# A change to a kernel

A Trainium2 kernel in Tile. Each change is traced through the code before it is run; then its result is given, and at the end why.

## The inputs

From the reference program:

~~~python
D_MODEL = 1024
BATCH = 1
SEQ = 1024
DEPTH = 1
CHUNK = 64
W_LRU = D_MODEL
LRU_HEADS = 16
LRU_HEAD_DIM = W_LRU // LRU_HEADS
CONV_WIDTH = 4
LRU_C = 8.0
W_POOL = D_MODEL
POOL_WINDOWS = (2, 4, 8, 16)
POOL_GROUPS = len(POOL_WINDOWS)
POOL_GROUP_DIM = W_POOL // POOL_GROUPS
LN_EPS = 1e-5
DEEPNORM_ALPHA = (2.0 * DEPTH) ** 0.25
DEEPNORM_BETA = (8.0 * DEPTH) ** -0.25
IN_WIDTH = 2 * W_LRU + 2 * W_POOL + 2 * D_MODEL
kernel_name = "hybrid_rglru_multiscale_pool_gated"
_drawn_inputs = setup_inputs
def setup_inputs(seed: int = 0) -> dict:
    key = jax.random.key(seed)
    ks = jax.random.split(key, 20)
    f32 = jnp.float32
    x = jax.random.normal(ks[0], (BATCH, SEQ, D_MODEL), f32)
    w_in = jax.random.normal(ks[1], (DEPTH, D_MODEL, IN_WIDTH), f32) * D_MODEL ** -0.5
    b_in = 0.01 * jax.random.normal(ks[2], (DEPTH, IN_WIDTH), f32)
    conv_w = jax.random.normal(ks[3], (DEPTH, CONV_WIDTH, W_LRU), f32) * CONV_WIDTH ** -0.5
    conv_b = 0.01 * jax.random.normal(ks[4], (DEPTH, W_LRU), f32)
    w_rgate = jax.random.normal(ks[5], (DEPTH, LRU_HEADS, LRU_HEAD_DIM, LRU_HEAD_DIM), f32) * LRU_HEAD_DIM ** -0.5
    b_rgate = 0.01 * jax.random.normal(ks[6], (DEPTH, W_LRU), f32)
    w_igate = jax.random.normal(ks[7], (DEPTH, LRU_HEADS, LRU_HEAD_DIM, LRU_HEAD_DIM), f32) * LRU_HEAD_DIM ** -0.5
    b_igate = 0.01 * jax.random.normal(ks[8], (DEPTH, W_LRU), f32)
    a_c = jax.random.uniform(ks[9], (DEPTH, W_LRU), f32, 0.9, 0.999)
    sig = a_c ** (1.0 / LRU_C)
    lru_lambda = jnp.log(sig) - jnp.log1p(-sig)
    w_pool = jax.random.normal(ks[10], (DEPTH, POOL_GROUPS, POOL_GROUP_DIM, POOL_GROUP_DIM), f32) * POOL_GROUP_DIM ** -0.5
    b_pool = 0.01 * jax.random.normal(ks[11], (DEPTH, W_POOL), f32)
    pool_scale = 1.0 + 0.1 * jax.random.normal(ks[12], (DEPTH, W_POOL), f32)
    w_proj_a = jax.random.normal(ks[13], (DEPTH, W_LRU, D_MODEL), f32) * (W_LRU ** -0.5 * DEEPNORM_BETA)
    w_proj_b = jax.random.normal(ks[14], (DEPTH, W_POOL, D_MODEL), f32) * (W_POOL ** -0.5 * DEEPNORM_BETA)
    w_out = jax.random.normal(ks[15], (DEPTH, D_MODEL, D_MODEL), f32) * (D_MODEL ** -0.5 * DEEPNORM_BETA)
    b_out = 0.01 * jax.random.normal(ks[16], (DEPTH, D_MODEL), f32)
    ln_gain = 1.0 + 0.02 * jax.random.normal(ks[17], (DEPTH, D_MODEL), f32)
    ln_bias = 0.02 * jax.random.normal(ks[18], (DEPTH, D_MODEL), f32)
    return {"x": x, "w_in": w_in, "b_in": b_in, "conv_w": conv_w, "conv_b": conv_b,
            "w_rgate": w_rgate, "b_rgate": b_rgate, "w_igate": w_igate, "b_igate": b_igate,
            "lru_lambda": lru_lambda, "w_pool": w_pool, "b_pool": b_pool, "pool_scale": pool_scale,
            "w_proj_a": w_proj_a, "w_proj_b": w_proj_b, "w_out": w_out, "b_out": b_out,
            "ln_gain": ln_gain, "ln_bias": ln_bias}
def setup_inputs(seed=0):
    import zlib
    import numpy as np
    out = dict(_drawn_inputs(seed))
    spreads = {}
    factors = {'b_in': 8.0,
     'conv_b': 8.0,
     'w_rgate': 2.686,
     'b_rgate': 200.0,
     'b_igate': 200.0,
     'b_pool': 8.0,
     'pool_scale': 6.966,
     'b_out': 6.838,
     'ln_gain': 23.812,
     'ln_bias': 24.028}
    for name, (base, spread) in spreads.items():
        noise = np.random.default_rng([zlib.crc32(name.encode()), seed]).standard_normal(out[name].shape)
        drawn = base * np.exp(spread * noise) if base else spread * noise
        out[name] = __import__('jax').numpy.asarray(drawn.astype(out[name].dtype))
    for name, factor in factors.items():
        out[name] = (out[name] * factor).astype(out[name].dtype)
    return out
~~~

## The kernel

This version passes the check below.

~~~python
from contextlib import ExitStack
import concourse.bass as bass
import concourse.tile as tile
from concourse import mybir
from concourse._compat import with_exitstack
F32 = mybir.dt.float32
F32R = mybir.dt.float32r
AF = mybir.ActivationFunctionType
ALU = mybir.AluOpType
P = 128
S = 1024
D = 1024
NK = D // P
H = 512
ALPHA = 2.0 ** 0.25
LRU_C = 8.0
EPS = 1e-5
WINDOWS = (2, 4, 8, 16)
PAD = 16
WARM = 8
NW = 14
NWORK = 10
FIRST = 100000
AHEAD = 500
C_BIN = 0
C_CONVB = 48
C_CONVW = 56
C_BR = 88
C_BI = 96
C_LAM = 104
C_BP = 112
C_PS = 120
NPC = 128
@with_exitstack
def layer_kernel(ctx: ExitStack, tc: tile.TileContext, xq, x, w_in, par, wg, w_pool, wpa, wpb, w_out, rows, out):
    nc = tc.nc
    def pool(name, bufs, space=None):
        kw = {} if space is None else {"space": space}
        return ctx.enter_context(tc.tile_pool(name=name, bufs=bufs, **kw))
    const = pool("const", 1)
    xpool = pool("xpool", 28)
    wpool = pool("wpool", NW)
    kpool = pool("kpool", NWORK)
    epool = pool("epool", 4)
    gpool = pool("gpool", 2)
    psum = pool("psum", 8, bass.MemoryType.PSUM)
    dram = pool("dram", 8, bass.MemoryType.DRAM)
    def xt(name, dt=F32R, shape=(P, 2, H)):
        return xpool.tile(list(shape), dt, tag="x", name=name)
    def wt(name, dt=F32R, shape=(P, 2, H)):
        return wpool.tile(list(shape), dt, tag="w", name=name)
    def kt(name, dt=F32, w=S):
        return kpool.tile([P, w], dt, tag="k", name=name)
    def et(name):
        return epool.tile([P, H], F32, tag="e", name=name)
    def bank(name):
        return psum.tile([P, H], F32, tag="ps", name=name)
    def spill(name):
        return dram.tile([P, S], F32, tag=name, name=name)
    ctx.enter_context(tc.manual_schedule(engines={mybir.EngineType.PE}))
    HALF = [slice(0, H), slice(H, S)]
    V, A = nc.vector, nc.scalar
    par_sb = const.tile([P, NPC], F32, name="par_sb")
    def pcol(base, c):
        return par_sb[:, base + c:base + c + 1]
    def split(raw, hi, lo):
        A.copy(hi, raw)
        V.tensor_tensor(lo, raw, hi.bitcast(F32), ALU.subtract)
    def passes(ps, w, m, first, last):
        (wh, wl), (mh, ml) = w, m
        for i, (a, b) in enumerate(((wh, mh), (wh, ml), (wl, mh))):
            nc.tensor.matmul(ps, a, b, start=first and i == 0, stop=last and i == 2, skip_group_check=True)
    KQ = 4
    class Weights:
        def __init__(self, name, w1, w2):
            self.name, self.out, self.tiles = name, {}, {}
            self.ra, self.rb = wt(f"ra_{name}", F32), wt(f"rb_{name}", F32)
            nc.sync.dma_start(self.ra, w1)
            nc.sync.dma_start(self.rb, w2)
        def pair(self, tag, js):
            hi, lo = self.tiles[tag] = wt(f"{tag}h_{self.name}"), wt(f"{tag}l_{self.name}")
            for i, j in enumerate(js):
                self.out[j] = (hi[:, i, :], lo[:, i, :])
            return hi, lo
        def split(self, tag, raw, js):
            split(raw, *self.pair(tag, js))
        def sums67(self):
            ra, rb = self.ra, self.rb
            self.p23, self.p14 = wt(f"p23_{self.name}", F32), wt(f"p14_{self.name}", F32)
            V.tensor_tensor(self.p14[:, 0, :], rb[:, 0, :], rb[:, 1, :], ALU.add)
            V.tensor_tensor(self.p23[:, 0, :], self.p14[:, 0, :], ra[:, 0, :], ALU.add)
            V.tensor_tensor(self.p23[:, 1, :], ra[:, 0, :], rb[:, 0, :], ALU.add)
        def sum53(self):
            V.tensor_tensor(self.p14[:, 1, :], self.p23[:, 0, :], self.ra[:, 1, :], ALU.add)
        def split4(self):
            hl = wt(f"wd_{self.name}")
            split(self.rb[:, 1, :], hl[:, 0, :], hl[:, 1, :])
            self.out[4] = (hl[:, 0, :], hl[:, 1, :])
        def step(self, js):
            if js == "12":
                self.split("wa", self.ra, (1, 2))
            elif js == "67":
                self.sums67()
                self.split("wb", self.p23, (6, 7))
            elif js == "53":
                self.sum53()
                self.split("wc", self.p14, (5, 3))
            else:
                self.split4()
    def product(ps, w, X, j, first, last):
        for q in range(KQ):
            sl = slice(q * P, (q + 1) * P)
            passes(ps, (w[j][0][:, sl], w[j][1][:, sl]), X[j][q], first and q == 0, last and q == KQ - 1)
    class Group:
        def __init__(self, name, w, X, *takes):
            self.name, self.w, self.X, self.takes = name, w, X, takes
        def mul(self, ps, j, first, last):
            product(ps, self.w, self.X, j, first, last)
        def copied(self, n, ps):
            t = et(f"{n}_{self.name}")
            with tc.high_priority(offset=FIRST):
                A.copy(t, ps)
            return t
        def take(self, i, *args):
            with tc.high_priority(offset=FIRST):
                self.takes[i](*args)
        def m1(self):
            self.a = bank(f"a_{self.name}")
            self.mul(self.a, 1, True, False)
            self.t1 = self.copied("m1", self.a)
        def m2(self):
            e = bank(f"e_{self.name}")
            self.mul(e, 2, True, True)
            self.take(0, e, self.t1)
        def m6(self):
            self.mul(self.a, 6, False, False)
            self.u2 = self.copied("u2", self.a)
        def m7(self):
            self.c = bank(f"c_{self.name}")
            self.mul(self.c, 7, True, False)
            self.t7 = self.copied("m7", self.c)
        def m5(self):
            self.mul(self.a, 5, False, False)
            self.take(3, self.a, self.t7)
        def m4(self):
            self.mul(self.c, 4, False, True)
            self.take(2, self.c, self.u2)
        def m3(self):
            self.mul(self.a, 3, False, True)
            self.take(1, self.a)
        def sums(self, between):
            self.m7()
            between()
            self.a = bank(f"a_{self.name}")
            self.mul(self.a, 6, True, False)
            self.u2 = self.copied("u2", self.a)
            self.m4()
            self.m5()
        def rest1(self):
            b = bank(f"b_{self.name}")
            self.mul(b, 1, True, True)
            self.t1 = self.copied("m1", b)
            with tc.high_priority(offset=FIRST):
                self.takes[4](self.t1)
        def rest3(self):
            self.mul(self.a, 3, False, True)
            self.take(1, self.a, self.t1)
    XA, ZA, XB, ZB, GA, GB = (8 * i for i in range(6))
    order = [("G", 0)]
    for c in range(6):
        order += [("A", c), ("G", c + 1)]
    order += [("A", 6), ("G", 7), ("A", 7)] + [("B", c) for c in range(NK)]
    def blocks_of(kind, c):
        if kind == "A":
            return XA + c, ZA + c
        if kind == "B":
            return XB + c, ZB + c
        sec = GA if c < 4 else GB
        return sec + c % 4, sec + c % 4 + 4
    def weights_steps(i):
        kind, c = order[i]
        n1, n2 = blocks_of(kind, c)
        return Weights(f"{kind}{c}", w_in[n1], w_in[n2])
    def load_group(i):
        with tc.high_priority(offset=AHEAD):
            w = weights_steps(i)
            for js in ("67", "53", "4", "12") if i >= len(order) - 2 else ("12", "67", "4", "53"):
                w.step(js)
        return w.out
    gw = {}
    def load_g(c):
        raw = gpool.tile([P, P], F32, tag="gr", name=f"gr{c}")
        hi = gpool.tile([P, P], F32R, tag="gh", name=f"gh{c}")
        lo = gpool.tile([P, P], F32R, tag="gl", name=f"gl{c}")
        nc.sync.dma_start(raw, wg[c])
        split(raw, hi, lo)
        gw[c] = hi, lo
    HEAD = [slice(0, 64), slice(64, 128)]
    LO, HI = HEAD
    sc_a = const.tile([P, 8], F32, name="sc_a")
    sc_t = const.tile([P, 8], F32, name="sc_t")
    def both(t, m1):
        for sl in HALF:
            V.tensor_tensor(t[:, sl], t[:, sl], m1, ALU.add)
    ya_d = [None] * NK
    def a_outputs(c):
        xp, zt = kt(f"xp{c}", w=S + 3), kt(f"z{c}")
        V.memset(xp[:, 0:3], 0.0)
        def c11(ps, m1):
            V.scalar_tensor_tensor(xp[:, 3:3 + H], ps, pcol(C_BIN + XA, c), m1, ALU.add, ALU.add)
        def c12(ps, rest=None):
            if rest is None:
                A.activation(xp[:, 3 + H:], ps, AF.Identity, bias=pcol(C_BIN + XA, c))
            else:
                V.scalar_tensor_tensor(xp[:, 3 + H:], ps, pcol(C_BIN + XA, c), rest, ALU.add, ALU.add)
        def c21(ps, u2):
            V.tensor_tensor(zt[:, HALF[0]], ps, u2, ALU.add)
        def c22(ps, m7):
            V.tensor_tensor(zt[:, HALF[1]], ps, m7, ALU.add)
        def c2(m1):
            both(zt, m1)
        return (xp, zt), (c11, c12, c21, c22, c2)
    def a_front(c, xp, zt):
        xc = kt(f"xc{c}")
        V.tensor_scalar(xc, xp[:, 0:S], pcol(C_CONVW, 4 * c), pcol(C_CONVB, c), ALU.mult, ALU.add)
        for j in range(1, 4):
            V.scalar_tensor_tensor(xc, xp[:, j:j + S], pcol(C_CONVW, 4 * c + j), xc, ALU.mult, ALU.add)
        xh, xl = kt(f"xch{c}", F32R), kt(f"xcl{c}", F32R)
        split(xc, xh, xl)
        A.activation(zt, zt, AF.Silu, bias=pcol(C_BIN + ZA, c), scale=-1.0)
        return xc, xh, xl
    def a_gates(c, xc, xh, xl, sz):
        gh, gl = gw[c]
        if c + 1 < NK:
            load_g(c + 1)
        r, i = kt(f"r{c}"), kt(f"i{c}")
        for h in range(2):
            pg = [bank(f"ps_g{c}_{h}_{n}") for n in range(2)]
            for k, (w, m) in enumerate(((gh, xh), (gh, xl), (gl, xh))):
                for n in range(2):
                    nc.tensor.matmul(pg[n], w[HEAD[n], :], m[HEAD[n], HALF[h]], start=k == 0, stop=k == 2)
            for t, half, ps, s, cb in ((r, LO, pg[0], LO, C_BR), (r, HI, pg[1], HI, C_BR),
                                       (i, LO, pg[0], HI, C_BI), (i, HI, pg[1], LO, C_BI)):
                A.activation(t[half, HALF[h]], ps[s], AF.Sigmoid, bias=par_sb[s, cb + c:cb + c + 1])
        a = kt(f"a{c}")
        A.activation(a, r, AF.Exp, scale=sc_a[:, c:c + 1])
        t = r
        A.activation(t, r, AF.Tanh, scale=sc_t[:, c:c + 1])
        V.tensor_tensor(i, i, xc, ALU.mult)
        V.scalar_tensor_tensor(i, a, 1.0, i, ALU.add, ALU.mult)
        V.scalar_tensor_tensor(a, a, 1.0, t, ALU.add, ALU.mult)
        V.tensor_scalar(a, a, -1.0, 1.0, ALU.mult, ALU.add)
        A.activation(t, t, AF.Sqrt)
        V.tensor_tensor(i, i, t, ALU.mult)
        hs = t
        V.tensor_tensor_scan(hs, a, i, 0.0, ALU.mult, ALU.add)
        V.tensor_tensor(hs, hs, sz, ALU.mult)
        ya_d[c] = spill(f"ya{c}")
        nc.sync.dma_start(ya_d[c], hs)
    sg_d = {}
    def g_outputs(sec, d):
        t = [kt(f"sg{sec}_{d + 4 * i}") for i in range(2)]
        def done(i, h, src, scale):
            A.activation(t[i][:, HALF[h]], src, AF.Sigmoid, bias=pcol(C_BIN + sec, d + 4 * i), scale=scale)
        def c11(ps, m1):
            V.tensor_tensor(t[0][:, HALF[0]], ps, m1, ALU.add)
        def c12(ps, rest=None):
            if rest is not None:
                V.tensor_tensor(rest, ps, rest, ALU.add)
                ps = rest
            done(0, 1, ps, 1.0)
        def c21(ps, u2):
            V.tensor_tensor(t[1][:, HALF[0]], ps, u2, ALU.add)
        def c22(ps, m7):
            V.tensor_tensor(t[1][:, HALF[1]], ps, m7, ALU.add)
        def store(i):
            sg_d[sec, d + 4 * i] = spill(f"sg{sec}_{d + 4 * i}")
            nc.sync.dma_start(sg_d[sec, d + 4 * i], t[i])
        def finish():
            done(0, 0, t[0][:, HALF[0]], 1.0)
            store(0)
            A.activation(t[1], t[1], AF.Sigmoid, bias=pcol(C_BIN + sec, d + 4), scale=-1.0)
            store(1)
        def plain(i, ps):
            for h in range(2):
                done(i, h, ps[h], 1.0)
            store(i)
        def c2(m1):
            both(t[1], m1)
        finish.plain = plain
        return finish, (c11, c12, c21, c22, c2)
    rcnt = const.tile([P, PAD], F32, name="rcnt")
    for t in range(PAD):
        nc.gpsimd.memset(rcnt[:, t:t + 1], 1.0 / (t + 1))
    yb_d = [None] * NK
    mixed = [None] * NK
    szb = [None] * NK
    def b_outputs(c):
        xp, zt = kt(f"xbp{c}", w=S + PAD), kt(f"zb{c}")
        V.memset(xp[:, 0:PAD], 0.0)
        def c11(ps, m1):
            V.scalar_tensor_tensor(xp[:, PAD:PAD + H], ps, pcol(C_BIN + XB, c), m1, ALU.add, ALU.add)
        def c12(ps, rest=None):
            if rest is None:
                A.activation(xp[:, PAD + H:], ps, AF.Identity, bias=pcol(C_BIN + XB, c))
            else:
                V.scalar_tensor_tensor(xp[:, PAD + H:], ps, pcol(C_BIN + XB, c), rest, ALU.add, ALU.add)
        def c21(ps, u2):
            V.tensor_tensor(zt[:, HALF[0]], ps, u2, ALU.add)
        def c22(ps, m7):
            V.tensor_tensor(zt[:, HALF[1]], ps, m7, ALU.add)
        def c2(m1):
            both(zt, m1)
        return (xp, zt), (c11, c12, c21, c22, c2)
    def b_front(c, xp, zt):
        win = WINDOWS[c // 2]
        cur, step, lo = xp, 1, 0
        n = 0
        while step < win:
            nxt = kt(f"sum{n}_{c}", w=S + PAD)
            lo += step
            V.tensor_tensor(nxt[:, lo:], cur[:, lo:], cur[:, lo - step:S + PAD - step], ALU.add)
            cur, step, n = nxt, step * 2, n + 1
        m = cur[:, PAD:]
        e = win - 1
        V.tensor_tensor(m[:, 0:e], m[:, 0:e], rcnt[:, 0:e], ALU.mult)
        V.tensor_tensor(m[:, 0:e], m[:, 0:e], xp[:, PAD:PAD + e], ALU.subtract)
        V.scalar_tensor_tensor(m[:, e:], m[:, e:], 1.0 / win, xp[:, PAD + e:], ALU.mult, ALU.subtract)
        mh, ml = kt(f"mixh{c}", F32R), kt(f"mixl{c}", F32R)
        split(m, mh, ml)
        mixed[c] = (mh, ml)
        A.activation(zt, zt, AF.Silu, bias=pcol(C_BIN + ZB, c), scale=-1.0)
        szb[c] = zt
    wp = {}
    def load_wp(g):
        raw = epool.tile([P, 2, 2 * P], F32, tag="e", name=f"wpr{g}")
        hl = wt(f"wp{g}")
        nc.sync.dma_start(raw, w_pool[g].rearrange("(k p) d -> p k d", p=P))
        r2 = raw.rearrange("p k d -> p (k d)")
        split(r2, hl[:, 0, :], hl[:, 1, :])
        wp[g] = hl
    def b_pool(g):
        hl = wp[g]
        for m in range(2):
            c = 2 * g + m
            y = szb[c]
            for h in range(2):
                ps = bank(f"ps_pool{c}_{h}")
                for k in range(2):
                    sl = slice(k * 2 * P + m * P, k * 2 * P + (m + 1) * P)
                    mh, ml = mixed[2 * g + k]
                    passes(ps, (hl[:, 0, sl], hl[:, 1, sl]), (mh[:, HALF[h]], ml[:, HALF[h]]), k == 0, k == 1)
                V.scalar_tensor_tensor(y[:, HALF[h]], ps, pcol(C_BP, c), y[:, HALF[h]], ALU.add, ALU.mult)
            A.mul(y, y, pcol(C_PS, c))
            yb_d[c] = spill(f"yb{c}")
            nc.sync.dma_start(yb_d[c], y)
    begin = ctx.enter_context(ExitStack())
    begin.enter_context(tc.manual_schedule(engines={mybir.EngineType.DVE, mybir.EngineType.Activation}))
    begin.enter_context(tc.high_priority(offset=FIRST))
    warm = kt("warm", F32R, H)
    V.memset(warm.bitcast(F32), 0.0)
    psw = bank("ps_warm")
    for i in range(WARM):
        nc.tensor.matmul(psw, warm[:, 0:P], warm, start=True, stop=True)
    first = blocks_of(*order[0])
    wr, wh, wl = [[f(f"{t}{n}") for n in range(2)] for t, f in
                  (("w0r", lambda n: wt(n, F32)), ("w0h", wt), ("w0l", wt))]
    xr = [[kt(f"xr{q}_{i}", F32) for i in range(2)] for q in range(KQ)]
    x13 = [[xt(f"x13{t}{q}") for t in "hl"] for q in range(KQ)]
    x2 = [xt(f"x2_{q}") for q in range(KQ)]
    xb = [xt(f"xb_{q}") for q in range(KQ)]
    def w0_part(t, n, a, b):
        return t[n].rearrange("p h (k m) -> p h k m", m=P)[:, :, a:b, :]
    def dma_w0(n, a, b):
        nc.sync.dma_start(w0_part(wr, n, a, b), w_in[first[n]].rearrange("p (h k) m -> p h k m", h=2)[:, :, a:b, :])
    def split_w0(n, a, b):
        split(*(w0_part(t, n, a, b) for t in (wr, wh, wl)))
    def dma_x(q, i, sl=slice(0, S)):
        nc.sync.dma_start(xr[q][i][:, sl], xq[q, i][:, sl])
    def quarter(q, kh, h):
        if kh == h:
            return x13[q][0][:, kh, :], x13[q][1][:, kh, :]
        t = x2[q] if kh else xb[q]
        return t[:, 0, :], t[:, 1, :]
    raws = {(0, 0): (0, 0), (1, 1): (0, 1), (0, 1): (1, 0), (1, 0): (1, 1)}
    def split_x(q, kh, h):
        i, p = raws[kh, h]
        split(xr[q][i][:, HALF[p]], *quarter(q, kh, h))
    ps0 = [[bank(f"ps_s{n}_{h}") for h in range(2)] for n in range(2)]
    def mm0(q, kh, h, n):
        sl = slice(q * P, (q + 1) * P)
        passes(ps0[n][h], (wh[n][:, kh, sl], wl[n][:, kh, sl]), quarter(q, kh, h),
               q == 0 and kh == h, q == KQ - 1 and kh != h)
    dma_w0(0, 0, 1)
    dma_x(0, 0, HALF[0])
    dma_w0(1, 0, 1)
    dma_x(0, 0, HALF[1])
    dma_x(0, 1, HALF[0])
    dma_x(0, 1, HALF[1])
    dma_w0(0, 1, KQ)
    dma_x(1, 0)
    dma_w0(1, 1, KQ)
    dma_x(1, 1)
    for q in range(2, KQ):
        dma_x(q, 0)
        dma_x(q, 1)
    nc.sync.dma_start(par_sb, par)
    X = {j: [None] * KQ for j in range(1, 8)}
    t13, t24 = [None] * KQ, [None] * KQ
    for q in range(KQ):
        X[1][q], X[2][q], X[3][q] = quarter(q, 0, 0), quarter(q, 1, 0), quarter(q, 1, 1)
    x57 = [[xt(f"x57{t}{q}") for t in "hl"] for q in range(KQ)]
    x64 = [[xt(f"x64{t}{q}") for t in "hl"] for q in range(KQ)]
    for q in range(KQ):
        for i, (a, b) in enumerate(((5, 6), (7, 4))):
            X[a][q] = (x57[q][0][:, i, :], x57[q][1][:, i, :])
            X[b][q] = (x64[q][0][:, i, :], x64[q][1][:, i, :])
    def hi(raw, t):
        A.copy(t, raw)
    def lo(raw, t, u):
        V.tensor_tensor(u, raw, t.bitcast(F32), ALU.subtract)
    def sum57(q):
        t13[q] = xt(f"t13_{q}", F32)
        r = xr[q][0].rearrange("p (i s) -> p i s", i=2)
        V.tensor_tensor(t13[q], r, xr[q][1][:, HALF[0]].unsqueeze(1).to_broadcast((P, 2, H)), ALU.subtract)
    def hi57(q):
        hi(t13[q], x57[q][0])
    def lo57(q):
        lo(t13[q], *x57[q])
    def sum6(q):
        t24[q] = wt(f"t24_{q}", F32)
        V.scalar_tensor_tensor(t24[q][:, 0, :], t13[q][:, 0, :], -1.0, xr[q][0][:, HALF[1]], ALU.mult, ALU.subtract)
    def sum4(q):
        V.scalar_tensor_tensor(t24[q][:, 1, :], t24[q][:, 0, :], -1.0, xr[q][1][:, HALF[1]], ALU.mult, ALU.subtract)
    def hi64(q, i):
        hi(t24[q][:, i, :], x64[q][0][:, i, :])
    def lo64(q, i):
        lo(t24[q][:, i, :], *(t[:, i, :] for t in x64[q]))
    def parts(q, between=None):
        r = xr[q][0].rearrange("p (i s) -> p i s", i=2)
        todo = [(r, *x13[q])] + [(xr[q][raws[p][0]][:, HALF[raws[p][1]]], *quarter(q, *p)) for p in ((0, 1), (1, 0))]
        if between is not None:
            split(*todo.pop(0))
            between()
        for raw, t, u in todo:
            hi(raw, t)
        for raw, t, u in todo:
            lo(raw, t, u)
        for kh, h in ((0, 0), (1, 1), (0, 1), (1, 0)):
            for n in range(2):
                mm0(q, kh, h, n)
    def each(f, qs, *a):
        for q in qs:
            f(q, *a)
    split_w0(0, 0, 1)
    for kh, h in ((0, 0), (1, 1), (0, 1), (1, 0)):
        split_x(0, kh, h)
        mm0(0, kh, h, 0)
        if kh == h == 0:
            split_w0(1, 0, 1)
        mm0(0, kh, h, 1)
    split_w0(0, 1, KQ)
    parts(1, lambda: split_w0(1, 1, KQ))
    w = weights_steps(1)
    lower, upper = (0, 1), (2, 3)
    each(sum57, lower)
    parts(2)
    each(hi57, lower)
    each(lo57, lower)
    parts(3)
    hi(w.ra, w.pair("wa", (1, 2))[0])
    each(sum57, upper)
    lo(w.ra, *w.tiles["wa"])
    w.sums67()
    w.sum53()
    each(hi57, upper)
    each(lo57, upper)
    w.split("wc", w.p14, (5, 3))
    w.split("wb", w.p23, (6, 7))
    each(sum6, lower)
    each(sum6, upper)
    outs = g_outputs(GA, 0)[0]
    tiles0, takes0 = a_outputs(0)
    g = Group("A0", w.out, X, *takes0)
    f5 = bank("f_A0")
    each(hi64, lower, 0)
    g.m1()
    g.m2()
    outs.plain(0, ps0[0])
    g.mul(f5, 5, True, False)
    t5 = g.copied("m5", f5)
    outs.plain(1, ps0[1])
    each(lo64, lower, 0)
    w.split4()
    g.m7()
    g.mul(f5, 3, False, True)
    each(hi64, upper, 0)
    each(lo64, upper, 0)
    V.tensor_tensor(t5, t5, g.t7, ALU.add)
    each(sum4, lower)
    each(hi64, lower, 1)
    each(lo64, lower, 1)
    each(sum4, upper)
    g.m6()
    each(hi64, upper, 1)
    each(lo64, upper, 1)
    g.take(1, f5, g.u2)
    g.take(3, g.a, t5)
    g.m4()
    begin.close()
    lam = par_sb[:, C_LAM:C_LAM + 8]
    sp = const.tile([P, 8], F32, name="sp")
    y = const.tile([P, 8], F32, name="sp_y")
    z = const.tile([P, 8], F32, name="sp_z")
    z2 = const.tile([P, 8], F32, name="sp_z2")
    acc = const.tile([P, 8], F32, name="sp_acc")
    nl = const.tile([P, 8], F32, name="sp_nl")
    nc.vector.tensor_scalar(nl, lam, -1.0, None, ALU.mult)
    nc.vector.tensor_tensor(y, lam, nl, ALU.min)
    nc.scalar.activation(y, y, AF.Exp)
    nc.vector.tensor_scalar(z, y, 2.0, None, ALU.add)
    nc.vector.reciprocal(z, z)
    nc.vector.tensor_tensor(z, z, y, ALU.mult)
    nc.vector.tensor_tensor(z2, z, z, ALU.mult)
    nc.vector.memset(acc, 2.0 / 19.0)
    for n in range(17, 0, -2):
        nc.vector.tensor_tensor(acc, acc, z2, ALU.mult)
        nc.vector.tensor_scalar(acc, acc, 2.0 / n, None, ALU.add)
    nc.vector.tensor_tensor(acc, acc, z, ALU.mult)
    nc.vector.scalar_tensor_tensor(sp, nl, 0.0, acc, ALU.max, ALU.add)
    nc.vector.tensor_scalar(sc_a, sp, -LRU_C, None, ALU.mult)
    nc.vector.tensor_scalar(sc_t, sp, 0.5 * LRU_C, None, ALU.mult)
    load_g(0)
    prev_m3 = prev_end = None
    due, last, ends, W = {}, [], [], {}
    for i in range(1, len(order)):
        kind, c = order[i]
        if i + 1 < len(order):
            W[i + 1] = load_group(i + 1)
        if kind == "B" and c % 2 == 1:
            load_wp(c // 2)
        if i == 1:
            tiles = tiles0
        elif kind == "A":
            tiles, takes = a_outputs(c)
        elif kind == "B":
            tiles, takes = b_outputs(c)
        else:
            finish, takes = g_outputs(GA if c < 4 else GB, c % 4)
        if i > 1:
            g = Group(f"{kind}{c}", W.pop(i), X, *takes)
        def between():
            for f in due.pop(i, []):
                f()
            if prev_m3:
                prev_m3()
            if prev_end:
                prev_end()
        if i == 1:
            prev_m3 = None
        elif i >= len(order) - 2:
            g.sums(between)
            prev_m3 = None
            last.append(g)
        else:
            g.m1()
            g.m7()
            between()
            g.m6()
            g.m2()
            g.m4()
            g.m5()
            if kind == "B" and order[i - 1][0] == "A":
                for f in due.pop(i + 1, []):
                    f()
            prev_m3 = g.m3
        if kind == "A":
            def prev_end(c=c, tiles=tiles, i=i):
                front = a_front(c, *tiles)
                due.setdefault(i + 2, []).append(lambda: a_gates(c, *front, tiles[1]))
        elif kind == "B":
            def prev_end(c=c, tiles=tiles, i=i):
                b_front(c, *tiles)
                if c % 2 == 1:
                    due.setdefault(i + 2, []).append(lambda: b_pool(c // 2))
        else:
            prev_end = finish
        if i >= len(order) - 2:
            ends.append(prev_end)
            prev_end = None
    def load_rows(name, src):
        raw, hi, lo = wt(f"wr_{name}", F32), wt(f"wh_{name}"), wt(f"wl_{name}")
        nc.sync.dma_start(raw, src)
        split(raw, hi, lo)
        return [(hi[:, k // KQ, (k % KQ) * P:(k % KQ + 1) * P], lo[:, k // KQ, (k % KQ) * P:(k % KQ + 1) * P])
                for k in range(NK)]
    def job(name, w, m):
        ps = [bank(f"ps_{name}_{h}") for h in range(2)]
        for k in range(NK):
            for a, b in ((w[k][0], m[k][0]), (w[k][0], m[k][1]), (w[k][1], m[k][0])):
                for h in range(2):
                    first = k == 0 and a is w[k][0] and b is m[k][0]
                    last = k == NK - 1 and a is w[k][1]
                    nc.tensor.matmul(ps[h], a, b[:, HALF[h]], start=first, stop=last)
        return ps
    def load_y(name, src):
        out = []
        for k in range(NK):
            raw = wt(f"{name}r{k}", F32, (P, S))
            nc.sync.dma_start(raw, src[k])
            hi, lo = xt(f"{name}h{k}", F32R, (P, S)), xt(f"{name}l{k}", F32R, (P, S))
            split(raw, hi, lo)
            out.append((hi, lo))
        return out
    names = [f"pa{d}" for d in range(NK)] + [f"pb{d}" for d in range(NK)]
    PW = {}
    def ahead(i):
        if i < len(names) and i not in PW:
            PW[i] = load_rows(names[i], (wpa if i < NK else wpb)[i % NK])
    ahead(0)
    with tc.high_priority(offset=AHEAD):
        ya = load_y("ya", ya_d)
    for f in ("rest1", "m2", "rest3"):
        for g in last:
            getattr(g, f)()
    for f in ends:
        f()
    ahead(1)
    mA = [None] * NK
    for d in range(NK):
        ahead(d + 2)
        mA[d] = xt(f"mA{d}", F32, (P, S))
        nc.sync.dma_start(mA[d], sg_d[GA, d])
        ps = job(f"pa{d}", PW.pop(d), ya)
        if d == 2:
            b_pool(3)
        for h in range(2):
            V.tensor_tensor(mA[d][:, HALF[h]], ps[h], mA[d][:, HALF[h]], ALU.mult)
    yb = load_y("yb", yb_d)
    mh, ml = [None] * NK, [None] * NK
    for d in range(NK):
        ahead(NK + d + 2)
        m = wt(f"m{d}", F32, (P, S))
        nc.sync.dma_start(m, sg_d[GB, d])
        ps = job(f"pb{d}", PW.pop(NK + d), yb)
        mh[d], ml[d] = xt(f"mh{d}", F32R, (P, S)), kt(f"ml{d}", F32R)
        for h in range(2):
            sl = HALF[h]
            V.tensor_tensor(m[:, sl], ps[h], m[:, sl], ALU.mult)
            V.tensor_tensor(m[:, sl], m[:, sl], mA[d][:, sl], ALU.add)
            split(m[:, sl], mh[d][:, sl], ml[d][:, sl])
    wo = {}
    for e in range(2):
        for k in range(NK):
            raw = et(f"wor{e}_{k}")
            nc.sync.dma_start(raw, w_out[k * P:(k + 1) * P, e * H:(e + 1) * H])
            hl = wt(f"wo{e}_{k}") if e == 0 else xt(f"wo{e}_{k}")
            split(raw, hl[:, 0, :], hl[:, 1, :])
            wo[e, k] = (hl[:, 0, :], hl[:, 1, :])
    rb = []
    for i in range(3):
        t = xt(f"row{i}", F32, (P, S))
        nc.sync.dma_start(t, rows[i:i + 1, :].to_broadcast((P, D)))
        rb.append(t)
    b_row, g_row, be_row = rb
    zt, stats = [], []
    for s in range(NK):
        t = xt(f"z{s}", F32, (P, S))
        nc.sync.dma_start(t, x[s * P:(s + 1) * P, :])
        V.scalar_tensor_tensor(t, t, ALPHA, b_row, ALU.mult, ALU.add)
        zt.append(t)
        stats.append(const.tile([P, 4 if s == NK - 1 else 2, 6], F32, name=f"stats{s}"))
    eps = const.tile([P, 1], F32, name="eps")
    nc.gpsimd.memset(eps, EPS)
    def o_mm(ps, s, e, ks, sl=slice(0, H)):
        for k in ks:
            wh, wl = (w[:, sl] for w in wo[e, k])
            a, b = mh[k][:, s * P:(s + 1) * P], ml[k][:, s * P:(s + 1) * P]
            for i, (l, r) in enumerate(((a, wh), (a, wl), (b, wh))):
                nc.tensor.matmul(ps, l, r, start=(k == 0 and i == 0), stop=(k == NK - 1 and i == 2))
    def o_evac(ps, s, lo, hi):
        w = D // stats[s].shape[1]
        nc.vector.tensor_tensor(zt[s][:, lo:hi], ps, zt[s][:, lo:hi], ALU.add)
        for c in range(lo, hi, w):
            nc.vector.bn_stats(stats[s][:, c // w, :], zt[s][:, c:c + w])
    def o_norm(s):
        mv = const.tile([P, 2], F32, name=f"mv{s}")
        sd = const.tile([P, 1], F32, name=f"sd{s}")
        nc.vector.bn_aggr(mv, stats[s])
        nc.scalar.activation(sd, mv[:, 1:2], AF.Sqrt, bias=eps)
        sls = [slice(e * H, (e + 1) * H) for e in range(2)]
        for sl in sls:
            nc.vector.scalar_tensor_tensor(zt[s][:, sl], zt[s][:, sl], mv[:, 0:1], g_row[:, sl], ALU.subtract, ALU.mult)
        nc.vector.reciprocal(sd, sd)
        for sl in sls:
            nc.vector.scalar_tensor_tensor(zt[s][:, sl], zt[s][:, sl], sd, be_row[:, sl], ALU.mult, ALU.add)
            nc.sync.dma_start(out[s * P:(s + 1) * P, sl], zt[s][:, sl])
    pre = []
    for s in range(3):
        ps = bank(f"ps_o{s}_0")
        o_mm(ps, s, 0, range(NK - 1))
        pre.append(ps)
    for s in range(NK):
        if s < 3:
            ps = pre[s]
            o_mm(ps, s, 0, [NK - 1])
        else:
            ps = bank(f"ps_o{s}_0")
            o_mm(ps, s, 0, range(NK))
        o_evac(ps, s, 0, H)
    for s in range(NK - 1):
        ps = bank(f"ps_o{s}_1")
        o_mm(ps, s, 1, range(NK))
        o_evac(ps, s, H, D)
        o_norm(s)
    s = NK - 1
    for w in (slice(0, H // 2), slice(H // 2, H)):
        ps = bank(f"ps_o{s}_1_{w.start}")[:, 0:H // 2]
        o_mm(ps, s, 1, range(NK), w)
        o_evac(ps, s, H + w.start, H + w.stop)
    o_norm(s)
def kernel(x, w_in, b_in, conv_w, conv_b, w_rgate, b_rgate, w_igate, b_igate, lru_lambda, w_pool, b_pool,
           pool_scale, w_proj_a, w_proj_b, w_out, b_out, ln_gain, ln_bias):
    import numpy as np
    import concourse.bacc as bacc
    from concourse.bass_utils import run_bass_kernel_spmd
    f = np.float32
    x2 = np.asarray(x)[0]
    def blocks(w):
        w = np.asarray(w)
        return np.ascontiguousarray(w.reshape(NK, P, -1, P).transpose(2, 1, 0, 3))
    def cols(v):
        return np.asarray(v).reshape(-1, P).T
    par = np.zeros((P, NPC), f)
    par[:, C_BIN:C_BIN + 48] = cols(b_in[0])
    par[:, C_CONVB:C_CONVB + 8] = cols(conv_b[0])
    par[:, C_CONVW:C_CONVW + 32] = np.asarray(conv_w[0]).reshape(4, NK, P).transpose(2, 1, 0).reshape(P, 32)
    par[:, C_BR:C_BR + 8] = cols(b_rgate[0])
    par[:, C_BI:C_BI + 8] = np.roll(cols(b_igate[0]), 64, axis=0)
    par[:, C_LAM:C_LAM + 8] = cols(lru_lambda[0])
    par[:, C_BP:C_BP + 8] = cols(b_pool[0])
    par[:, C_PS:C_PS + 8] = cols(pool_scale[0])
    wr, wi = (np.asarray(w[0]).reshape(NK, 2, 64, 64) for w in (w_rgate, w_igate))
    wg = np.ascontiguousarray(np.concatenate(
        [np.concatenate([wr[:, 0], wi[:, 0]], axis=2), np.concatenate([wi[:, 1], wr[:, 1]], axis=2)], axis=1))
    rows = np.stack([np.asarray(b_out[0]), np.asarray(ln_gain[0]), np.asarray(ln_bias[0])])
    xt = x2.T.reshape(2, 4, P, 2, H)
    xq = np.stack([np.stack([xt[0, :, :, 0], xt[1, :, :, 1]], axis=2), np.stack([xt[0, :, :, 1], xt[1, :, :, 0]], axis=2)], axis=1)
    arrays = {
        "xq": np.ascontiguousarray(xq).reshape(4, 2, P, S),
        "x": np.ascontiguousarray(x2),
        "w_in": blocks(w_in[0]),
        "par": par,
        "wg": wg,
        "w_pool": np.ascontiguousarray(w_pool[0]),
        "wpa": blocks(w_proj_a[0]),
        "wpb": blocks(w_proj_b[0]),
        "w_out": np.ascontiguousarray(w_out[0]),
        "rows": rows,
    }
    nc = bacc.Bacc("TRN2", target_bir_lowering=False, num_devices=1, dynamic_dma_scratch_size=2048)
    args = [nc.dram_tensor(f"in_{n}", a.shape, mybir.dt.from_np(a.dtype), kind="ExternalInput").ap()
            for n, a in arrays.items()]
    o = nc.dram_tensor("out_0", (S, D), F32, kind="ExternalOutput")
    with tile.TileContext(nc) as tc:
        layer_kernel(tc, *args, o.ap())
    r = run_bass_kernel_spmd(nc, [{f"in_{n}": a for n, a in arrays.items()}], core_ids=[0])
    return r.results[0]["out_0"].reshape(1, S, D)
~~~

## The check

Each version is built for the chip and then run in the instruction-level simulator with its race detector on. The run must end, and the outputs must be finite and agree with the reference within bounds. A version can fail by a data race, a semaphore race, a deadlock, NaN or inf, wrong values, a read of memory that it has not written, or a refusal by the build. The simulator fills memory that was never written with NaN and refuses most reads of bytes that still belong to an earlier tile. Tile gives a tile its slot at its first write; tiles of one tag take their slots in the order in which the code first writes them, while other ready work may be reordered; a deadlock over slots is found when the kernel is built.

## Change 1, to the kernel above

~~~diff
--- before.py
+++ after.py
@@ -202,7 +202,13 @@
     def both(t, m1):
         for sl in HALF:
             V.tensor_tensor(t[:, sl], t[:, sl], m1, ALU.add)
-    ya_d = [None] * NK
+    y_d = {n: (dram.tile([NK, P, S], F32, tag=f"y{n}", name=f"y{n}"),
+               dram.tile([NK, P, S], F32, tag=f"ny{n}", name=f"ny{n}")) for n in "ab"}
+    def store_y(n, c, y):
+        ny = kt(f"ny{n}{c}")
+        A.mul(ny, y, -1.0)
+        for t, src in zip(y_d[n], (y, ny)):
+            nc.sync.dma_start(t[c], src)
     def a_outputs(c):
         xp, zt = kt(f"xp{c}", w=S + 3), kt(f"z{c}")
         V.memset(xp[:, 0:3], 0.0)
@@ -255,8 +261,7 @@
         hs = t
         V.tensor_tensor_scan(hs, a, i, 0.0, ALU.mult, ALU.add)
         V.tensor_tensor(hs, hs, sz, ALU.mult)
-        ya_d[c] = spill(f"ya{c}")
-        nc.sync.dma_start(ya_d[c], hs)
+        store_y("a", c, hs)
     sg_d = {}
     def g_outputs(sec, d):
         t = [kt(f"sg{sec}_{d + 4 * i}") for i in range(2)]
@@ -292,7 +297,6 @@
     rcnt = const.tile([P, PAD], F32, name="rcnt")
     for t in range(PAD):
         nc.gpsimd.memset(rcnt[:, t:t + 1], 1.0 / (t + 1))
-    yb_d = [None] * NK
     mixed = [None] * NK
     szb = [None] * NK
     def b_outputs(c):
@@ -352,8 +356,7 @@
                     passes(ps, (hl[:, 0, sl], hl[:, 1, sl]), (mh[:, HALF[h]], ml[:, HALF[h]]), k == 0, k == 1)
                 V.scalar_tensor_tensor(y[:, HALF[h]], ps, pcol(C_BP, c), y[:, HALF[h]], ALU.add, ALU.mult)
             A.mul(y, y, pcol(C_PS, c))
-            yb_d[c] = spill(f"yb{c}")
-            nc.sync.dma_start(yb_d[c], y)
+            store_y("b", c, y)
     begin = ctx.enter_context(ExitStack())
     begin.enter_context(tc.manual_schedule(engines={mybir.EngineType.DVE, mybir.EngineType.Activation}))
     begin.enter_context(tc.high_priority(offset=FIRST))
@@ -588,67 +591,115 @@
         if i >= len(order) - 2:
             ends.append(prev_end)
             prev_end = None
-    def load_rows(name, src):
-        raw, hi, lo = wt(f"wr_{name}", F32), wt(f"wh_{name}"), wt(f"wl_{name}")
-        nc.sync.dma_start(raw, src)
-        split(raw, hi, lo)
-        return [(hi[:, k // KQ, (k % KQ) * P:(k % KQ + 1) * P], lo[:, k // KQ, (k % KQ) * P:(k % KQ + 1) * P])
-                for k in range(NK)]
-    def job(name, w, m):
-        ps = [bank(f"ps_{name}_{h}") for h in range(2)]
-        for k in range(NK):
-            for a, b in ((w[k][0], m[k][0]), (w[k][0], m[k][1]), (w[k][1], m[k][0])):
-                for h in range(2):
-                    first = k == 0 and a is w[k][0] and b is m[k][0]
-                    last = k == NK - 1 and a is w[k][1]
-                    nc.tensor.matmul(ps[h], a, b[:, HALF[h]], start=first, stop=last)
-        return ps
-    def load_y(name, src):
+    def summed(name, terms):
+        t = dram.tile([KQ, P, H], F32, tag=name, name=name)
+        nc.gpsimd.dma_start(t, terms[0])
+        for u in terms[1:]:
+            nc.gpsimd.dma_start(t, u, accum_op=ALU.add, max_dma_last_dim=2048)
+        return t
+    def weight_sums(n, w):
+        a11, a12, a21, a22 = (w[KQ * i:KQ * i + KQ, :, KQ * k:KQ * k + KQ, :].rearrange("n p k m -> n p (k m)")
+                              for i in range(2) for k in range(2))
+        p1 = summed(f"p1{n}", (a21, a22))
+        p2 = summed(f"p2{n}", (a11, p1))
+        return {1: a11, 2: a12, 4: a22, 5: p1, 6: p2, 7: summed(f"p3{n}", (a11, a21)), 3: summed(f"p4{n}", (a12, p2))}
+    def input_sums(n):
+        (b11, b12, b21, b22), (n11, n12, n21, n22) = (
+            [t[KQ * k:KQ * k + KQ, :, HALF[h]] for k in range(2) for h in range(2)] for t in y_d[n])
+        t1 = summed(f"t1{n}", (b11, n12))
+        return {1: b11, 2: b21, 3: b22, 5: t1, 6: summed(f"t2{n}", (b12, n11, n22)), 7: summed(f"t3{n}", (b22, n12)),
+                4: summed(f"t4{n}", (t1, b22, n21))}
+    ORDER = (1, 2, 6, 7, 5, 4, 3)
+    steps = [(n, j) for n in "ab" for j in ORDER]
+    src, ops = {}, {}
+    def operand(name, d):
         out = []
-        for k in range(NK):
-            raw = wt(f"{name}r{k}", F32, (P, S))
-            nc.sync.dma_start(raw, src[k])
-            hi, lo = xt(f"{name}h{k}", F32R, (P, S)), xt(f"{name}l{k}", F32R, (P, S))
+        for i in range(2):
+            raw, hi, lo = wt(f"{name}r{i}", F32), xt(f"{name}h{i}"), xt(f"{name}l{i}")
+            nc.sync.dma_start(raw, d[2 * i:2 * i + 2].rearrange("g p c -> p g c"))
             split(raw, hi, lo)
-            out.append((hi, lo))
+            out += [(hi[:, k, :], lo[:, k, :]) for k in range(2)]
         return out
-    names = [f"pa{d}" for d in range(NK)] + [f"pb{d}" for d in range(NK)]
-    PW = {}
     def ahead(i):
-        if i < len(names) and i not in PW:
-            PW[i] = load_rows(names[i], (wpa if i < NK else wpb)[i % NK])
+        if i < len(steps) and i not in ops:
+            n, j = steps[i]
+            with tc.high_priority(offset=AHEAD):
+                ops[i] = [operand(f"{t}{n}{j}", src[t, n][j]) for t in "xw"]
+    for n, w in (("a", wpa), ("b", wpb)):
+        src["w", n] = weight_sums(n, w)
+    src["x", "a"] = input_sums("a")
     ahead(0)
-    with tc.high_priority(offset=AHEAD):
-        ya = load_y("ya", ya_d)
     for f in ("rest1", "m2", "rest3"):
         for g in last:
             getattr(g, f)()
     for f in ends:
         f()
-    ahead(1)
     mA = [None] * NK
-    for d in range(NK):
-        ahead(d + 2)
-        mA[d] = xt(f"mA{d}", F32, (P, S))
-        nc.sync.dma_start(mA[d], sg_d[GA, d])
-        ps = job(f"pa{d}", PW.pop(d), ya)
-        if d == 2:
-            b_pool(3)
-        for h in range(2):
-            V.tensor_tensor(mA[d][:, HALF[h]], ps[h], mA[d][:, HALF[h]], ALU.mult)
-    yb = load_y("yb", yb_d)
     mh, ml = [None] * NK, [None] * NK
-    for d in range(NK):
-        ahead(NK + d + 2)
-        m = wt(f"m{d}", F32, (P, S))
-        nc.sync.dma_start(m, sg_d[GB, d])
-        ps = job(f"pb{d}", PW.pop(NK + d), yb)
-        mh[d], ml[d] = xt(f"mh{d}", F32R, (P, S)), kt(f"ml{d}", F32R)
-        for h in range(2):
-            sl = HALF[h]
-            V.tensor_tensor(m[:, sl], ps[h], m[:, sl], ALU.mult)
-            V.tensor_tensor(m[:, sl], m[:, sl], mA[d][:, sl], ALU.add)
-            split(m[:, sl], mh[d][:, sl], ml[d][:, sl])
+    def load_sg(sec, d):
+        t = kt(f"sgl{sec}_{d}")
+        nc.sync.dma_start(t, sg_d[sec, d])
+        return t
+    def split_m(d, scale):
+        mh[d], ml[d] = xt(f"mh{d}", F32R, (P, S)), wt(f"ml{d}", F32R, (P, S))
+        A.mul(mh[d], mA[d], scale)
+        V.scalar_tensor_tensor(ml[d], mA[d], scale, mh[d].bitcast(F32), ALU.mult, ALU.subtract)
+    for n, sec in (("a", GA), ("b", GB)):
+        a, c, m1, um = [[None] * KQ for _ in range(4)]
+        sg = {}
+        def into(d, h, t):
+            if n == "b":
+                V.tensor_tensor(mA[d][:, HALF[h]], mA[d][:, HALF[h]], t, ALU.add)
+        def place(d, h, t):
+            return mA[d][:, HALF[h]] if n == "a" else t
+        for j in ORDER:
+            i = steps.index((n, j))
+            if (n, j) == ("a", 6):
+                b_pool(3)
+            if (n, j) == ("a", 7):
+                src["x", "b"] = input_sums("b")
+            ahead(i + 1)
+            X_, W_ = ops.pop(i)
+            for g in range(KQ):
+                if j == 1:
+                    a[g] = bank(f"pa_{n}{g}")
+                elif j == 7:
+                    c[g] = bank(f"pc_{n}{g}")
+                ps = a[g] if j in (1, 6, 5, 3) else c[g] if j != 2 else bank(f"pe_{n}{g}")
+                for q in range(KQ):
+                    sl = slice(q * P, (q + 1) * P)
+                    passes(ps, (W_[g][0][:, sl], W_[g][1][:, sl]), X_[q],
+                           j in (1, 2, 7) and q == 0, j in (2, 4, 3) and q == KQ - 1)
+                d1, d2 = g, g + KQ
+                with tc.high_priority(offset=FIRST):
+                    if j == 1:
+                        m1[g] = et(f"m1_{n}{g}")
+                        A.copy(m1[g], ps)
+                    elif j == 6:
+                        um[g] = kt(f"um_{n}{g}")
+                        A.copy(um[g][:, HALF[0]], ps)
+                    elif j == 7:
+                        A.copy(um[g][:, HALF[1]], ps)
+                if j in (2, 5, 4):
+                    d, h = {2: (d1, 0), 5: (d2, 1), 4: (d2, 0)}[j]
+                    t = m1[g] if j == 2 else um[g][:, HALF[h]]
+                    if j in (2, 5):
+                        if n == "a":
+                            mA[d] = xt(f"mA{d}", F32, (P, S))
+                        sg[d] = load_sg(sec, d)
+                    with tc.high_priority(offset=FIRST):
+                        V.tensor_tensor(t, ps, t, ALU.add)
+                    V.tensor_tensor(place(d, h, t), t, sg[d][:, HALF[h]], ALU.mult)
+                    into(d, h, t)
+                    if n == "b" and j == 4:
+                        split_m(d2, -1.0)
+                elif j == 3:
+                    t = et(f"c12_{n}{g}") if n == "b" else None
+                    with tc.high_priority(offset=FIRST):
+                        V.tensor_tensor(place(d1, 1, t), ps, sg[d1][:, HALF[1]], ALU.mult)
+                    into(d1, 1, t)
+                    if n == "b":
+                        split_m(d1, 1.0)
     wo = {}
     for e in range(2):
         for k in range(NK):
~~~

### Trace

1. The diff, hunk by hunk.
- Before `a_outputs`: `ya_d` goes. `y_d` holds four DRAM tiles [8, 128, 1024]. `store_y` adds a `k` tile `ny…`, a ScalarE negate and two stores.
- `a_gates` and `b_pool`: each spill becomes a `store_y` call. `yb_d` goes.
- After the main loop: `load_rows`, `job` and `load_y` go. `summed` builds DRAM sums by accumulating GpSimd DMAs. `operand` takes 2 `w` and 4 `x` slots per call. A 14-step loop uses 8 banks (`pa`, `pe`, `pc`), `k` tiles `um` and `sgl`, and `e` tiles `m1` and `c12`. `split_m` puts `mh` in tag `x` and `ml` in tag `w`, where `ml` was in tag `k`.
- The last hunk's closing context is `wo = {}` and its loops; the output stage is untouched.

2. Who writes `y_d` before `input_sums` reads it? `order` has 24 entries: A7 is 15, B0 is 16, B7 is 23. `a_gates(7)` is due at 17, so all eight `t[c]` of "a" are stored inside the main loop, before `src["x", "a"] = input_sums("a")`. For "b", `b_pool(2)` is due at 23 and `b_pool(3)` is called at step ("a", 6). `input_sums("b")` comes at ("a", 7). Every slice is written first under its own name.

3. Do the sums match the scheme in the passing code? The old input forms are X5 = b11−b12, X7 = b22−b12, X6 = b12−b11−b22 and X4 = b11−b12+b22−b21. The new ones are `(b11, n12)`, `(b22, n12)`, `(b12, n11, n22)` and `(t1, b22, n21)`: equal. The old weight forms are 5 = a21+a22, 6 = a11+a21+a22, 7 = a11+a21 and 3 = 6+a12. `p1`, `p2`, `p3` and `p4` give the same. Each later DMA in `summed` accumulates onto `t`. The Trainium skill's DMA page warns that an accumulate must wait for an earlier access to the same bytes, and allows accumulation on GpSimd only. The issuer is `nc.gpsimd`, and Tile tracks writes and reads of the DRAM tile `t`, so the wait is generated.

4. Output algebra. Bank `a` collects 1, 6, 5, 3 and `c` collects 7, 4. c11 is m2 plus the copy of m1. c22 is (1+6+5)+m7. c21 is (7+4)+`um` half 0, which holds 1+6. c12 is 1+6+5+3. The second row comes out negated, as in `g_outputs`, where `scale=-1.0` undoes it; here `split_m(d2, -1.0)` does. The values close.

5. PSUM: four `a`, then four transient `pe`, then `b_pool(3)` with four transient banks before any `pc`, then four `c`. That is 8 at most. For "b", `pa_b0` follows steps 4 and 3 of "a" on PE, and the evacuations there need no later bank. `start` on 1, 2 and 7 opens each bank, and no two groups share one.

6. Tag `k`, 10 slots. Step 2 takes 4 `sgl`. Before step 6, `mixh/mixl` 6 and 7 plus two `zb` are 6 more: 10 in all. Does `b_pool(3)` need a new `k` tile before its matmuls? No, `nyb6` comes after them, and the four mixed tiles free once the pool matmuls finish.
Later, 4 `sgl` (d1) + 4 `um` + 4 `sgl` (d2) = 12 > 10. Is that a cycle? At step 5, g = 2, the load of `sg[6]` has no slot. The add `V.tensor_tensor(t, ps, t, ALU.add)` does not need `sg`, and step 4's matmuls write the `c` banks, which no step-5 add or multiply reads, so PE can go on to step 4. There g = 0 uses the loaded `sg[4]` and releases `um[0]` and `sg[4]`. Only PE has a manual schedule by then (`begin.close()`), so DVE work may pass the waiting multiply. Step 4's operands were requested at the head of step 5, before `mA[6]`. This closes.

7. Tag `x`, 28 slots. The resident X tiles are x13 8, x2 4, x57 8 and x64 8 = 28. `ahead(0)` needs 8; after the last `sums`, x57 and x64 have had their last readers, so 16 free. In the loop: 8 current + 8 ahead + 8 `mA` = 24. At step 4 of "b", `mh[4]` makes 25, and each `split_m` then releases its `mA`. The end stage holds 8 `mh` + 8 `wo1` + 3 rows + 8 `z` = 27. This fits.

8. Tag `w`, `NW = 14`. In the step loop, raws take 4 per step and two steps may coexist, plus `wp3`: 9, all transient. Then `ml[d]` comes from `wt(f"ml{d}", F32R, (P, S))`, eight tiles, written in the order 4..7 (step 4) and 0..3 (step 3). How long do they live? `o_mm` reads `ml[k]` for every s and for both e = 0 and e = 1, so none is released until the e = 1 pass, whose last s uses all eight.

9. What else takes `w` in the output stage? `hl = wt(f"wo{e}_{k}") if e == 0 else xt(f"wo{e}_{k}")`: eight tiles for e = 0, each read by `o_mm(ps, s, 0, …)` up to s = 7. Demand is 8 `ml` + 8 `wo0` = 16 against 14. In the old code `ml` was `kt`, so only 8 were needed.

10. Can a release come between? By tag order the `ml` tiles take 8 slots and `wo0_0..wo0_5` the other 6. `wo0_6` needs one release.
PE runs in written order. Its first output job is `o_mm(ps, 0, 0, range(NK - 1))`, k = 0..6, and at k = 6 it reads `wo[0, 6]`. A release of `wo0_0` needs the e = 0 job of s = 7, later on PE. A release of any `ml` needs e = 1, later still. `raw` there is an `e` tile and adds no `w` slot. The step loop's raws are gone by then and free nothing further. So `wo0_6` waits for a slot that only matmuls behind its own reader can free.

11. Remaining places. `A.mul(mh[d], mA[d], scale)` and the DVE subtract read SBUF and write SBUF, which is legal. `e` tiles: four `m1`, released in step 2, then four `c12`; this fits. The builder's handling of `max_dma_last_dim=2048` is not printed, so nothing is concluded from it.

12. Weighing: data sources, algebra, banks and tags `x`, `k` and `e` close. The one fault is tag `w`: 16 simultaneously live tiles in 14 slots with PE order fixed, a cycle on every schedule and one the build's slot allocation meets. A refusal of the accumulating DMA at build time is a smaller possibility. The forecast is a slot deadlock at `wo0_6`.

Verdict before the run: it deadlocks (chance of passing: 4 in 100).

### Result

The version deadlocked.

~~~text
DeadlockException: Deadlock detected!
Tile wo0_6_5375 (needed by I-5376, InstTensorCopy from kernel.py::67) is waiting for a slot of tag 'w' of pool 'wpool' (bufs=14); all of that tag's slots are held by ml0_5283, ml1_5302, ml2_5321, ml3_5340, ml4_5207, ml5_5226, ml6_5245, ml7_5264, wo0_0_5345, wo0_1_5350, wo0_2_5355, wo0_3_5360, wo0_4_5365, wo0_5_5370.
If the tiles on a line above must be live at the same time, raise bufs= for their tag or give some of them another tag.
  line 816, in kernel: with tile.TileContext(nc) as tc:
~~~

## Trying a fix

Steps 8 to 10 found it: the refused `wo0_6` is the seventh of eight `wo0` tiles, and the listed holders `ml0` to `ml7` plus `wo0_0` to `wo0_5` are the counted 14. At least two `ml` tiles must leave tag `w`; `ml0` to `ml3` can use idle `k` slots.

~~~diff
--- before.py
+++ after.py
@@ -642,5 +642,6 @@
         return t
     def split_m(d, scale):
-        mh[d], ml[d] = xt(f"mh{d}", F32R, (P, S)), wt(f"ml{d}", F32R, (P, S))
+        mh[d] = xt(f"mh{d}", F32R, (P, S))
+        ml[d] = kt(f"ml{d}", F32R) if d < KQ else wt(f"ml{d}", F32R, (P, S))
         A.mul(mh[d], mA[d], scale)
         V.scalar_tensor_tensor(ml[d], mA[d], scale, mh[d].bitcast(F32), ALU.mult, ALU.subtract)
~~~

Tag `w` now needs 4 `ml` plus 8 `wo0`, 12 of 14 slots; during step 4 of "b", 8 raws plus 4 `ml` are also 12. In tag `k`, `um` and the second-row `sgl` end with step 4, so 4 `sgl` plus 4 `ml` need 8 of 10. Pool sizes and shapes stay. The remaining risk is a fault the deadlock hid, in the accumulating DMAs or the values; success is likelier. Chance of passing: 80 in 100.

The patched version passed the check.

The pass confirms that tag `w` holds the rest once `ml0` to `ml3` use tag `k`; the patched version was not run on a chip. The patch cures the fault for the check and keeps the change's new sums and steps. It gives up four spare `k` slots. "At least two `ml` tiles must leave tag `w`" is too strong: moving two `wo0` tiles would also bring its demand to 14.

## Why change 1 failed

A tile of a tag whose `bufs` slots are all held waits for a release. With PE in a manual order, a release that hangs on a matmul behind the waiting tile's own reader never comes. The rule follows from how tiles get slots and from the kernel's `tc.manual_schedule`. Before the change `ml` was `kt(f"ml{d}", F32R)`, which kept it out of tag `w`.

On a chip. The build stops while the instructions are being ordered, so no program exists and nothing reaches a chip.

The trace in hindsight. The forecast was right, and for the reported cause. Steps 8 to 10 decided it.

One reason in step 6 is false: `nyb6` does not come after all the matmuls of `b_pool(3)`. `store_y` for c = 6 is written before the matmuls of c = 7. The conclusion stands, because the matmuls of c = 7 need no new `k` tile and PE does not wait for `nyb6`. The 12 > 10 count in tag `k` of step 6 recounts correctly. The patched version leaves every `sgl` and `um` tile in `k`, and its pass bears out that the wait closes.

Steps 11 and 12 left open the accumulating DMAs with `max_dma_last_dim=2048`. The repair does not touch `summed`, so the patched version has them and the check accepts them there.

To carry over. When a change moves long-lived tiles to another tag, count them together with the tiles of that tag that are live at the same time, in later, unchanged stages too. If the count exceeds the slots, check whether a reader in a fixed engine order needs a tile whose slot only later instructions on that engine can free.
